# A change to a kernel

A Trainium2 kernel in raw Bass. Each change is traced through the code before it is run; then its result is given, and at the end why.

## The inputs

From the reference program:

~~~python
D_MODEL = 1024
BATCH = 1
SEQ = 256
DEPTH = 2
N_META = 16
BLOCK = 128
MLA_HEADS = 4
Q_LORA = 256
KV_LORA = 256
QK_NOPE = 128
QK_ROPE = 64
QK_HEAD = QK_NOPE + QK_ROPE
V_HEAD = 128
MLA_WIDTH = MLA_HEADS * V_HEAD
RET_HEADS = 4
RET_HEAD = 128
RET_WIDTH = RET_HEADS * RET_HEAD
MIX_WIDTH = MLA_WIDTH + RET_WIDTH
IN_SIZES = (Q_LORA, KV_LORA, QK_ROPE, RET_WIDTH, RET_WIDTH, RET_WIDTH, RET_WIDTH)
N_IN = sum(IN_SIZES)
D_FF = -(-(8 * D_MODEL) // (3 * 256)) * 256
ROPE_BASE = 10000.0
EPS = 1e-6
NEG_INF = -1e30
GRID_W = 64
CTX_LEN = 256
N_MIXERS = 3
N_POOL_LAYERS = len(range(0, DEPTH, N_MIXERS))
N_DIFF_LAYERS = len(range(1, DEPTH, N_MIXERS))
N_NAT_LAYERS = len(range(2, DEPTH, N_MIXERS))
D_FF_2 = ((8 * D_MODEL // 3 + 255) // 256) * 256
N_MOD = 9
POOL_WINDOWS = (2, 4, 8, 16)
POOL_GROUPS = len(POOL_WINDOWS)
POOL_GW = D_MODEL // POOL_GROUPS
DIFF_HEADS = 8
DIFF_HD = D_MODEL // DIFF_HEADS // 2
NAT_HEADS = 16
NAT_HD = D_MODEL // NAT_HEADS
def setup_inputs(seed=0):
    out = dict(first_inputs(seed))
    for name, value in second_inputs(seed + 1).items():
        if name != "x":
            out[name + "_2"] = value
    return out
def setup_inputs(seed=0):
    import zlib
    import numpy as np
    out = dict(_drawn_inputs(seed))
    spreads = {}
    factors = {'q_a_norm_g': 4.433,
     'q_norm_g': 4.878,
     'k_norm_g': 4.316,
     'mla_out_norm_g': 3.22,
     'ret_norm_g': 5.916,
     'ret_norm_b': 5.604,
     'ffn_norm_g': 3.307,
     'ada_b_2': 6.915,
     'pool_scale_2': 23.113,
     'diff_lam_2': 6.103,
     'diff_subln_g_2': 200.0,
     'ctx_2': 3.047,
     'norm_g_2': 4.728,
     'ffn_w_in_2': 2.729,
     'ffn_w_out_2': 2.731}
    for name, (base, spread) in spreads.items():
        noise = np.random.default_rng([zlib.crc32(name.encode()), seed]).standard_normal(out[name].shape)
        drawn = base * np.exp(spread * noise) if base else spread * noise
        out[name] = __import__('jax').numpy.asarray(drawn.astype(out[name].dtype))
    for name, factor in factors.items():
        out[name] = (out[name] * factor).astype(out[name].dtype)
    return out
~~~

## The kernel

This version passes the check below. Parts that the changes do not touch are left out, as marked.

~~~python
from contextlib import ExitStack
import numpy as np
import concourse.bass as bass
from concourse import mybir
F32 = mybir.dt.float32
F32R = mybir.dt.float32r
ALU = mybir.AluOpType
ACT = mybir.ActivationFunctionType
AX = mybir.AxisListType
P = 128
D = 1024
KT = D // P
DEPTH = 2
# ... lines 14 to 47 left out
B2 = DEPTH * L1_SLOTS
# ... lines 49 to 63 left out
NC_ = C_EPS + 2
# ... lines 65 to 108 left out
def build(nc, dram, out):
    ctx = ExitStack()
    with ctx:
# ... lines 112 to 133 left out
        tab = sb("tab", [P, NC_])
        vec1 = sb("vec1", [P, DEPTH * NV1])
# ... lines 136 to 142 left out
        mods = sb("mods", [P, DEPTH * MOD_T, 2])
        amul = sb("amul", [P, DEPTH * 3 * KT, 2])
        gcol = sb("gcol", [P, DEPTH * 3 * KT, 2])
# ... lines 146 to 197 left out
        mbt = ctx.enter_context(nc.psum_tensor("mbt", [P, 4, 512], F32))
        mb = [mbt[:, i, :] for i in range(4)]
# ... lines 200 to 226 left out
        mla_max, mla_nm, mla_exp, mla_inv, mla_turn, mla_pt, mla_o, mla_osq = (sem(n) for n in (
            "mla_max", "mla_nm", "mla_exp", "mla_inv", "mla_turn", "mla_pt", "mla_o", "mla_osq"))
        mla_s, mla_ss, mla_mean, mla_rcol, mla_f, mla_y, scale_ready = (sem(n) for n in (
            "mla_s", "mla_ss", "mla_mean", "mla_rcol", "mla_f", "mla_y", "scale_ready"))
        mla_ot, mo_hi, mo_lo = sem("mla_ot"), sem("mo_hi"), sem("mo_lo")
# ... lines 232 to 253 left out
        ident = tab[:, C_ID:C_ID + P]
        ones = tab[:, C_ONES:C_ONES + P]
        sel = [tab[:, C_SEL0:C_SEL0 + 1], tab[:, C_SEL1:C_SEL1 + 1]]
        eps = tab[:, C_EPS:C_EPS + 1]
# ... lines 258 to 306 left out
        def ada_phases():
# ... lines 308 to 315 left out
            assert it == DEPTH * MOD_T
            return r
        PHASES = ada_phases()
# ... lines 319 to 328 left out
        def turn_of(L, q):
            return 3 * L + m_tiles(L).index(q)
# ... lines 331 to 376 left out
        def _(sp):
# ... lines 378 to 384 left out
            sp.dma_start(tab[:, 0:C_CM], dram["tab"][:, 0:C_CM]).then_inc(tab_in, 16)
# ... lines 386 to 388 left out
            def rest(i):
                a = slice(REST[i], REST[i + 1])
                sp.dma_start(tab[:, a], dram["tab"][:, a]).then_inc(rest_in, 16)
# ... lines 392 to 405 left out
            for L in range(DEPTH):
# ... lines 407 to 458 left out
        def _(pool):
            nc.gpsimd.memset(mhalf[:, :], -0.5).then_inc(half_ready, 1)
            pool.wait_ge(half_ready, 1)
            def load_ada(f):
                for ph in range(4):
                    it, n, final, _ = PHASES[f, ph]
# ... lines 465 to 483 left out
            def rope(r0, k, item, n, ra, ready):
                tile, _, cc, _ = item
# ... lines 486 to 488 left out
                nc.gpsimd.tensor_tensor(ra[:, k % 2, :], tile, tab[:, cc:cc + n], ALU.mult).then_inc(rot_c, 1)
# ... lines 490 to 503 left out
            for L in range(DEPTH):
                base = L * L1_SLOTS
                norm(2 * L)
                if L == DEPTH - 1:
# ... lines 508 to 516 left out
                if L == DEPTH - 1:
# ... lines 518 to 520 left out
                if L == DEPTH - 1:
                    context_sum(range(4, 6))
                power(M_RET, 12, ret_mean, ret_rcol, L)
                if L == DEPTH - 1:
                    context_sum(range(6, KT))
                for q in m_tiles(L):
                    power(M_MLA + 4 * q, 4, mla_mean, mla_rcol, turn_of(L, q))
                norm(2 * L + 1)
                if L == DEPTH - 1:
# ... lines 530 to 546 left out
            def d_rotations(ks):
                for k in ks:
                    rope(DEPTH * ROPES1, k, rope2(k), SEQ, drot_a, lambda e, k=k: e.wait_ge(evac_done, done_at(rope2_slot(k))))
# ... lines 550 to 562 left out
        def _(pe):
            mm = nc.tensor.matmul
            def norm_sums(ni):
                tt = token_tiles(NORMS[ni][1])
                pe.wait_ge(sq_used, summed(ni) + KT - 1 + 2)
                for j, (t0, _, _) in enumerate(tt):
# ... lines 569 to 571 left out
                for j, (t0, _, _) in enumerate(tt):
# ... lines 573 to 581 left out
            def norm_rows(ni):
                tt = token_tiles(NORMS[ni][1])
                pe.wait_ge(rcol_ready, chain(ni) + 1)
                for j, (t0, c0, size) in enumerate(tt):
                    last = mm(mb[1][:, t0 + c0:t0 + c0 + size], rcol[:, j:j + 1].to_broadcast([P, P]), ident[:, c0:c0 + size],
                              start=True, stop=True)
                last.then_inc(row_ready, 1)
            def keep_clock(n, bank, x=None):
                x = tab[:, 0:T1] if x is None else x
                for _ in range(n):
                    mm(bank[:, 0:T1], x[:, 0:P], x, start=True, stop=True)
            def norm(ni):
                first, second, third = FILL[ni]
                if ni == 9:
                    tile_sums(ni)
                    keep_clock(second, mb[1])
                    norm_rows(ni)
                    keep_clock(third, mb[3])
                    return
                keep_clock(first, mb[1])
                norm_sums(ni)
                keep_clock(second, mb[1])
                norm_rows(ni)
                keep_clock(third, mb[0])
# ... lines 606 to 610 left out
            def context_rows():
                pe.wait_ge(cs_rcol, 1)
                for j in range(2):
                    last = mm(mb[3][:, j * P:(j + 1) * P], rcol[:, M_CTX + j:M_CTX + j + 1].to_broadcast([P, P]), ident,
# ... lines 615 to 632 left out
            def half_rows(ni, c):
                pe.wait_ge(hrcol_ready, half_chain(ni, c) + 1)
                for j in range(2):
                    last = mm(mb[1 + 2 * c][:, j * P:(j + 1) * P], rcol[:, 2 * c + j:2 * c + j + 1].to_broadcast([P, P]), ident,
# ... lines 637 to 681 left out
                pe.wait_ge(k_lo, EARLY_K.index(ni) + 1)
                pe.wait_ge(evac_done, free_at(2 * p))
                gemm_part(0, hi, lo, 1, range(0, 4), xc_ready, ctx_tiles(ni))
                norm_sums(ni)
                pe.wait_ge(lo_ready, done_at(2 * p))
                gemm_part(0, hi, lo, 1, range(4, KT), xc_ready, ctx_tiles(ni))
                pe.wait_ge(lo_ready, done_at(2 * p + 1))
                pe.wait_ge(evac_done, free_at(2 * p + 1))
                gemm_part(1, hi, lo, 1, range(0, 4), xc_ready, ctx_tiles(ni))
                norm_rows(ni)
                gemm_part(1, hi, lo, 1, range(4, KT), xc_ready, ctx_tiles(ni))
                for b in range(2):
                    gemm_part(b, hi, lo, 0, range(KT), xn_ready, ni * KT, True)
            def gemm_first(p, b, kt, mt, hi, lo, n, ready, r0, order=None, part=(True, True), wh=w_hi, wl=w_lo,
                           early=None):
                s = 2 * p + b
                if early is None:
                    pe.wait_ge(lo_ready, done_at(s))
                else:
                    pe.wait_ge(k_lo, early)
                pe.wait_ge(evac_done, free_at(s))
                order = order or list(range(kt))
                for i, k in enumerate(order):
                    first, final = part[0] and i == 0, part[1] and i == len(order) - 1
                    if early is not None and k == KT // 2:
                        pe.wait_ge(lo_ready, done_at(s))
                    pe.wait_ge(ready, r0 + i + 1)
                    for m in range(mt):
                        o = gp[b][m][:, 0:n]
                        j = m * kt + k
                        mm(o, wh[b][:, j, :], hi(k), start=first, stop=False)
                        mm(o, wh[b][:, j, :], lo(k), start=False, stop=False)
                        last = mm(o, wl[b][:, j, :], hi(k), start=False, stop=final)
                if part[1]:
                    last.then_inc(slot_done, 1)
            def gemm(p, b, kt, mt, hi, lo, n, ready=None, r0=0, early=None, thin=None, between=None, wh=w_hi, wl=w_lo):
                s = 2 * p + b
                if ready is not None:
                    pe.wait_ge(ready, r0 + kt - 2)
                if early is None:
                    pe.wait_ge(lo_ready, done_at(s))
                else:
                    pe.wait_ge(first_lo, early)
                pe.wait_ge(evac_done, free_at(s))
                for m in range(mt):
                    if m == 1 and early is not None:
                        pe.wait_ge(lo_ready, done_at(s))
                    if m == 1 and between is not None:
                        between()
                    o = gp[b][m][:, 0:n]
                    for k in range(kt):
                        if ready is not None and m == 0 and k >= kt - 2:
                            pe.wait_ge(ready, r0 + k + 1)
                        j = m * kt + k
                        mm(o, wh[b][:, j, :], hi(k), start=(k == 0), stop=False)
                        mm(o, wh[b][:, j, :], lo(k), start=False, stop=False)
                        last = mm(o, wl[b][:, j, :], hi(k), start=False, stop=(k == kt - 1))
                        if thin is not None and m == 0:
                            thin(k)
                last.then_inc(slot_done, 1)
            def xn(ni, n):
                a = slice(XN_AT[ni], XN_AT[ni] + n)
                return (lambda k: xn_hi[:, k, a]), (lambda k: xn_lo[:, k, a])
            def mid(f, n):
                a = slice(MID_AT[f], MID_AT[f] + n)
                return (lambda k: mid_hi[:, k, a]), (lambda k: mid_lo[:, k, a])
            def ffn(p0, f, xi, n, after, before=None):
                hi, lo = xn(xi, n)
                mh, ml = mid(f, n)
                for half, (up, cnt) in enumerate(((FF_A // 2, FF_A), (FF_B // 2, FF_B))):
                    if half == 0:
                        if after in HALVED:
                            gemm_pair_x(p0, after, hi, lo, xi * KT, False)
                            for b in range(2):
                                gemm_part(b, hi, lo, 1, range(KT), xc_ready, ctx_tiles(after), True)
                        elif after == CTX_NORM:
                            gemm_pair_ctx(p0, after, hi, lo)
                        elif after in LATE:
                            def late_rows():
                                norm_rows(after)
# ... lines 762 to 767 stand in the diff
                            gemm(p0, 1, KT, 2, hi, lo, n, between=late_rows, wh=up_hi[f], wl=up_lo[f])
                        else:
                            gemm_first(p0, 0, KT, 2, hi, lo, n, xn_ready, xi * KT)
                            gemm_first(p0, 1, KT, 2, hi, lo, n, xn_ready, xi * KT, early=EARLY_K.index(after) + 1)
                    with pe.Fori(1 - half, up) as i:
                        for b in range(2):
                            gemm(p0 + i, b, KT, 2, hi, lo, n, wh=up_hi[f], wl=up_lo[f])
                    p0 = p0 + up
                    halved = half == 1 and before in HALVED
                    with pe.Fori(0, KT // 2 - halved) as i:
                        for b in range(2):
                            gemm(p0 + i, b, cnt, 1, mh, ml, n, mid_ready, f * FF_T + (0 if half == 0 else FF_A))
                    p0 = p0 + KT // 2
                    if halved:
                        for b in range(2):
                            gemm_half(p0 - 1, b, cnt, 0, mh, ml, 0, half_done)
                        gemm_half(p0 - 1, 0, cnt, 1, mh, ml, 1, slot_done, 4, lambda: half_columns(before, 0))
                        gemm_half(p0 - 1, 1, cnt, 1, mh, ml, 1, slot_done, 0, lambda: half_rows(before, 0))
            def perm(r0, k, item, n, ready, bank):
                tile, cp, _, _ = item
                ready(pe)
                if k >= 2:
                    pe.wait_ge(rot_s, r0 + k - 1)
                mm(bank[:, 0:n], tab[:, cp:cp + P], tile, start=True, stop=True).then_inc(perm_ready, 1)
            def layer1(L):
                base = L * L1_SLOTS
                pl = L * (L1_SLOTS // 2)
                hi, lo = xn(2 * L, T1)
                gemm_first(pl, 0, KT, 2, hi, lo, T1, xn_ready, 2 * L * KT, early=EARLY_K.index(2 * L) + 1)
                if L == 0:
                    gemm_first(pl, 1, KT, 2, hi, lo, T1, xn_ready, 0, early=EARLY_K.index(SECOND) + 1)
                else:
                    gemm(pl, 1, KT, 2, hi, lo, T1, between=lambda: norm_sums(2 * L))
                def v_turn(r):
                    for j, (t0, tn_) in enumerate(MTOK if r else TOK):
                        for h in range(HEADS):
                            o, z = VT[j][0:tn_, h * P:(h + 1) * P], zv[:, h, t0:t0 + tn_]
                            if r:
                                last = nc.tensor.transpose(o, z, ident)
                            else:
                                last = mm(o, z, tab[:, C_CENTRE:C_CENTRE + P], start=True, stop=True)
                        last.then_inc(vt_ready, 1)
                def tile_gemm(i, j0, kt, hi, lo, ks=None, thin=None):
                    ks = ks or range(kt)
                    s = slot_base(L) + (sum(i > t for t in LAST_TILE))
                    if ks[0] == 0:
                        pe.wait_ge(lo_ready, done_at(s))
                        if i < 2:
                            pe.wait_ge(evac_done, done_at(base + S_RV))
                        else:
                            wait_evac(pe, L, i - 2)
                    o = gflat[i % 2][:, 0:T1]
                    for k in ks:
                        mm(o, w_hi[s % 2][:, j0 + k, :], hi(k), start=(k == 0), stop=False)
                        mm(o, w_hi[s % 2][:, j0 + k, :], lo(k), start=False, stop=False)
                        last = mm(o, w_lo[s % 2][:, j0 + k, :], hi(k), start=False, stop=(k == kt - 1))
                        if thin is not None:
                            thin(k)
                    if ks[-1] == kt - 1:
                        last.then_inc(slot_done if i in LAST_TILE else tile_done, 1)
                def rows(bank, c, tt, step):
                    for j, (t0, c0, size) in enumerate(tt):
                        r = rcol[:, c + j * step:c + j * step + 1].to_broadcast([P, P])
                        last = mm(bank[:, t0 + c0:t0 + c0 + size], r, ident[:, c0:c0 + size], start=True, stop=True)
                    return last
                if L == 0:
                    pe.wait_ge(tab_in, 16)
                    gemm(pl + 1, 0, KT, 2, hi, lo, T1, between=lambda: norm_sums(0))
                    norm_rows(0)
                else:
                    gemm(pl + 1, 0, KT, 2, hi, lo, T1, between=lambda: norm_rows(2 * L))
                lat_sums = [(j, t, k) for j in range(2) for t in range(len(TT1)) for k in range(LORA_T)]
                def lat_thin(k):
                    for j, t, i in lat_sums[2 * k:2 * k + 2]:
                        t0 = TT1[t][0]
                        last = mm(mb[0][:, 3 * j + t:3 * j + t + 1], qsq[:, 2 * j + i, t0:t0 + P], ones[:, 0:1],
                                  start=(i == 0), stop=(i == 1))
                        if (j, t, i) == lat_sums[-1]:
                            last.then_inc(lat_col, 1)
                pe.wait_ge(evac_done, done_at(base + 1))
# ... lines 848 to 861 left out
                    if h >= 2:
                        pe.wait_ge(rp_ready, L * HEADS + h - 1)
                    else:
                        pe.wait_ge(v_ready, L * 6 + 2 + h)
                    for j, (t0, tn_) in enumerate(TOK):
                        last = mm(RS[h % 2][0:tn_, RET_AT[j]:RET_AT[j] + T1 - t0], zk[:, h, t0:t0 + tn_], zq[:, h, t0:T1],
                                  start=True, stop=True)
                    last.then_inc(rs_ready, 1)
                def r_pv(h):
                    pe.wait_ge(rp_ready, L * HEADS + h + 1)
                    if h >= 2:
                        pe.wait_ge(ro_ready, L * HEADS + h - 1)
                    else:
                        pe.wait_ge(evac_done, done_at(base + S_RV + 1))
                    for j, (t0, tn_) in enumerate(TOK):
                        last = mm(RO[h % 2][:, t0:T1], v_ret[0:tn_, j, h * P:(h + 1) * P],
                                  ret_p[0:tn_, h % 2, RET_AT[j]:RET_AT[j] + T1 - t0], start=(j == 0), stop=(j == 2))
                    last.then_inc(rpv_done, 1)
                def gate(m, ks, thin=None):
                    tile_gemm(T_RG + m, 4 if m == 0 else 0, KT, hi, lo, ks, thin)
                def q_thin(k):
                    for i in range(2 * k, 2 * k + 2):
                        q, h = i // HEADS, i % HEADS
                        if q not in m_tiles(L):
                            continue
                        t0, tn_ = MTOK[q]
                        last = mm(mb[1][0:tn_, i:i + 1], qsq[:, h, t0:t0 + tn_], ones[:, 0:1], start=True, stop=True)
                        if i == 11:
                            last.then_inc(q_col, 1)
                def k_thin(k):
                    for i in range(2 * k, 2 * k + 2):
                        t0 = TT1[i // HEADS][0]
                        last = mm(mb[0][:, i:i + 1], ksq[:, i % HEADS, t0:t0 + P], ones[:, 0:1], start=True, stop=True)
                        if i == 11:
                            last.then_inc(k_col, 1)
                def r_thin(k):
                    for i in range(2 * k - 4, 2 * k - 2) if k >= 2 else ():
                        t0 = TT1[i // HEADS][0]
                        last = mm(RO[0][:, i:i + 1], sqb[:, i % HEADS, t0:t0 + P], ones[:, 0:1], start=True, stop=True)
                        if i == 11:
                            last.then_inc(ret_col, 1)
                first, second = range(0, KT // 2), range(KT // 2, KT)
                tile_gemm(T_KPE, 0, KT, hi, lo)
                pe.wait_ge(lat_t, L * 4 + 4)
                pe.wait_ge(late_scale, 4 * L + 4)
                v_turn(0)
                pe.wait_ge(lat_ready, L * 4 + LORA_T)
                for m in range(4):
                    q_gemm(T_Q + m, KT + m * LORA_T)
                r_scores(0)
                perm(L * ROPES1, 8, rope1(8), T1, lambda e: e.wait_ge(kpe_ready, 2 * L + 2), ROT2[0])
                for m in range(2):
                    q_gemm(T_Q + 4 + m, m * LORA_T)
                r_scores(1)
                pe.wait_ge(lat_ready, L * 4 + 4)
                kv_gemm(0, 4)
                r_pv(0)
                kv_gemm(1, 8)
                r_scores(2)
                r_pv(1)
                kv_gemm(2, 12)
                for k in (9, 10):
                    perm(L * ROPES1, k, rope1(k), T1, lambda e, k=k: e.wait_ge(qr_gain, L * 2 + k - 8), ROT2[k % 2])
                r_scores(3)
                kv_gemm(3, 0)
                r_pv(2)
                pe.wait_ge(rot_s, L * ROPES1 + 11)
                pe.wait_ge(qk_sq, L * 19 + 11)
                def qk_thin(k):
                    if k < 6:
                        q_thin(k)
                        return
                    pe.wait_ge(qk_sq, L * 19 + 19)
                    k_thin(k - 6)
                gate(0, first, qk_thin)
                r_pv(3)
                gate(0, second, qk_thin)
                gate(1, first, lambda k: k_thin(k + 2))
                wait_evac(pe, L, T_KV + 7)
                pe.wait_ge(rp_ready, L * HEADS + 4)
# ... lines 942 to 953 stand in the diff
                def m_scores(q):
                    t0, tn_ = MTOK[q]
                    end = t0 + tn_
                    if q == 2:
                        for pair in ((0, 1), (2, 3)):
                            for h in pair:
                                mm(mb[h][:, 0:end], qf[:, h, t0:end], kf[:, h, 0:end], start=True, stop=False)
                                mm(mb[h][:, t0:end], ident[:, :], tab[:, C_MASK:C_MASK + P], start=False, stop=False)
                            for h in pair:
                                r = slice(64 * (h % 2), 64 * (h % 2) + 64)
                                last = mm(mb[h][:, 0:end], qf[r, 4 + h // 2, t0:end], krp[r, h, 0:end], start=False, stop=True)
                        last.then_inc(mla_s, 1)
                        return
                    for h in range(HEADS):
                        o, w = (RO[1], 288 + 16 * h) if q == 0 else (RO[h // 2], 144 * (h % 2)) if q == 1 else (mb[h], 0)
                        a = o[0:tn_, w:w + end]
                        mm(a, qf[:, h, t0:end], kf[:, h, 0:end], start=True, stop=False)
                        mm(a, qf[:, 4 + h // 2, t0:end], krp[:, h, 0:end], start=False, stop=False)
                        last = mm(o[0:tn_, w + t0:w + end], ident[:, 0:tn_], tab[:, C_MASK:C_MASK + tn_], start=False, stop=True)
                    last.then_inc(mla_s, 1)
                def m_turn(q):
                    tn_ = MTOK[q][1]
                    pe.wait_ge(mla_exp, turn_of(L, q) + 1)
                    for j in range(q + 1):
                        t0, ks = MTOK[j]
                        for h in range(HEADS):
                            last = nc.tensor.transpose(mb[2 if q == 0 else j][0:ks, h * tn_:(h + 1) * tn_],
                                                       prob[q][0:tn_, h, t0:t0 + ks], ident[0:tn_, 0:tn_])
                    last.then_inc(mla_turn, 1)
                def m_pv(q):
                    tn_ = MTOK[q][1]
                    pe.wait_ge(mla_pt, turn_of(L, q) + 1)
                    for h in range(HEADS):
                        for j in range(q + 1):
                            ks = MTOK[j][1]
                            last = mm(MO[q][0:tn_, h * P:(h + 1) * P], turned[q][j][0:ks, h * tn_:(h + 1) * tn_],
                                      v_ret[0:ks, j, h * P:(h + 1) * P], start=(j == 0), stop=(j == q))
                    last.then_inc(mla_o, 1)
                def mo_turn(q):
                    tn_ = MTOK[q][1]
                    pe.wait_ge(mla_y, turn_of(L, q) + 1)
                    for h in range(HEADS):
                        last = nc.tensor.transpose(MO_T[q][h // 2][:, h * tn_:(h + 1) * tn_], mo[q][0:tn_, h * P:(h + 1) * P],
                                                   ident[0:tn_, 0:tn_])
                    last.then_inc(mla_ot, 1)
                pe.wait_ge(an_ready, L + 1)
                pe.wait_ge(rope_done, L * ROPES1 + 11)
                m_scores(2)
                gate(3, range(KT))
                pe.wait_ge(ret_rcol, L + 1)
                ret_rows((0, 1))
                wait_evac(pe, L, T_RG + 2)
                wait_evac(pe, L, T_RG + 3)
                ret_rows((2, 3))
                pe.wait_ge(ret_v, L * 4 + 2)
                if L == 0:
                    m_scores(0)
                m_scores(1)
                m_turn(2)
                c0, n = OUT_TOK[L]
                def hi(k):
                    at = (MO_AT if k < HEADS else Y_AT)[L] + c0
                    return (cn_hi if k < HEADS else xn_hi)[:, k, at:at + n]
                def lo(k):
                    at = (MO_AT if k < HEADS else Y_AT)[L] + c0
                    return (cn_lo if k < HEADS else xn_lo)[:, k, at:at + n]
                def out_part(b, ks):
                    s = 2 * (pl + S_OUT // 2) + b
                    pe.wait_ge(lo_ready, done_at(s))
                    pe.wait_ge(evac_done, free_at(s))
                    for k in ks:
                        if k >= HEADS and b == 0:
                            pe.wait_ge(y_ready, L * HEADS + k - HEADS + 1)
                        for m in range(2):
                            o = gp[b][m][:, 0:n]
                            j = m * KT + k
                            mm(o, w_hi[b][:, j, :], hi(k), start=(k == HEADS), stop=False)
                            mm(o, w_hi[b][:, j, :], lo(k), start=False, stop=False)
                            last = mm(o, w_lo[b][:, j, :], hi(k), start=False, stop=False)
                    return last
                def out_tokens(b, q):
                    first = MTOK[2][0] - c0
                    a = slice(0, n) if b == 1 else slice(first, n) if q == 2 else slice(0, first)
                    for k in range(HEADS):
                        if b == 0:
                            pe.wait_ge(mo_lo, HEADS * turn_of(L, q) + k + 1)
                        for m in range(2):
                            o = gp[b][m][:, a]
                            j = m * KT + k
                            mm(o, w_hi[b][:, j, :], hi(k)[:, a], start=False, stop=False)
                            mm(o, w_hi[b][:, j, :], lo(k)[:, a], start=False, stop=False)
# ... lines 1045 to 1050 stand in the diff
                m_turn(1)
                out_part(0, (6,))
                if L == 0:
# ... lines 1054 to 1066 stand in the diff
                gemm(pl + S_OUT // 2 + 1, 1, KT, 2, hi, lo, n)
                ffn(pl + S_FFN1 // 2, L, 2 * L + 1, n, 2 * L + 1)
            pe.wait_ge(tok_in[0], 16)
            keep_clock(START_FILL, mb[1], R[:, 0, 0:T1])
            for L in range(DEPTH):
                layer1(L)
            ffn(S_F2 // 2, 2, 4, T2, 4, 5)
            def mix_in(c, g):
                b = g // 2
                if c == 0:
                    pe.wait_ge(xn_ready, 5 * KT + 2 * g + 2)
                else:
                    pe.wait_ge(xc_ready, ctx_tiles(5) + 2 * g + 2)
                    pe.wait_ge(pool_res, 2 * g + 2)
                for j in range(2):
                    o = gflat[g][:, j * SEQ:(j + 1) * SEQ]
                    a = slice(c * SEQ + j * P, c * SEQ + (j + 1) * P)
                    for k in range(2):
                        t = slice(4 * (g % 2) + 2 * k, 4 * (g % 2) + 2 * k + 2)
                        wh = w_hi[b][:, t, :].rearrange("p m n -> p (m n)")
                        wl = w_lo[b][:, t, :].rearrange("p m n -> p (m n)")
                        mm(o, xn_hi[:, 2 * g + k, a], wh, start=(k == 0), stop=False)
                        mm(o, xn_lo[:, 2 * g + k, a], wh, start=False, stop=False)
                        last = mm(o, xn_hi[:, 2 * g + k, a], wl, start=False, stop=(k == 1))
                last.then_inc(slot_done if c == 1 and g % 2 == 1 else z_done, 1)
            def mix_out(c, g):
                pe.wait_ge(z_ready, 4 * c + g + 1)
                for m in range(2):
                    for j in range(2):
                        t0 = j * (SEQ - BAND)
                        band = tab[:, C_BAND + (2 * g + j) * BAND:C_BAND + (2 * g + j + 1) * BAND]
                        last = mm(gflat[g][:, m * SEQ + t0:m * SEQ + t0 + BAND], zp[:, g, j, m * P:(m + 1) * P], band,
                                  start=(j == 0), stop=(j == 1), skip_group_check=True)
                last.then_inc(pool_y, 1)
            def pool_sums(c, ks):
                for k in ks:
                    pe.wait_ge(pool_sq, c * KT + k + 1)
                    for j in range(2):
                        last = mm(mb[2 * j][:, 2 + c:3 + c], sqb[:, k % 4, j * P:(j + 1) * P], ones[:, 0:1],
                                  start=(k == 0), stop=(k == KT - 1))
                        if k == KT - 1:
                            last.then_inc(hcol_done, 1)
                    if k < KT - 1:
                        last.then_inc(pool_sq_used, 1)
            pe.wait_ge(lo_ready, done_at(S_POOL))
            pe.wait_ge(evac_done, free_at(S_POOL))
            mix_in(0, 0)
            half_columns(5, 1)
            mix_in(0, 1)
            mix_out(0, 0)
            pe.wait_ge(lo_ready, done_at(S_POOL + 1))
            pe.wait_ge(evac_done, free_at(S_POOL + 1))
            mix_in(0, 2)
            half_rows(5, 1)
            mix_out(0, 1)
            mix_in(0, 3)
            pool_sums(0, range(0, 2))
            mix_out(0, 2)
            mix_in(1, 0)
            pool_sums(0, range(2, 4))
            mix_out(0, 3)
            mix_in(1, 1)
            pool_sums(0, range(4, 6))
            mix_in(1, 2)
            pool_sums(0, range(6, KT))
            mix_out(1, 0)
            mix_in(1, 3)
            mix_out(1, 1)
            pool_sums(1, range(0, 2))
            mix_out(1, 2)
            half_rows(6, 0)
            keep_clock(7, mb[3])
            pool_sums(1, range(2, 4))
            mix_out(1, 3)
            pool_sums(1, range(4, 6))
            ffn(S_F3 // 2, 3, 6, T2, 6, 7)
            ffn(S_F4 // 2, 4, 7, T2, 7, 8)
            hq, lq = xn(8, SEQ)
            ha, la = xn(8, T2)
            gemm_pair_x(S_QKV // 2, 8, hq, lq, 8 * KT, True)
            r0 = DEPTH * ROPES1
# ... lines 1148 to 1218 left out
            def d_turn(u):
# ... lines 1220 to 1224 left out
                for j in range(4):
                    last = nc.tensor.transpose(mb[2][:, j * P:(j + 1) * P], dp[:, u % 2, 0, j * P:(j + 1) * P], ident)
# ... lines 1227 to 1237 left out
            def o_turned(g):
                pe.wait_ge(o_y, g + 1)
                for i in range(4):
                    last = nc.tensor.transpose(mb[2][:, i * P:(i + 1) * P], dy[:, i * P:(i + 1) * P], ident)
# ... lines 1242 to 1286 left out
        def _(act):
# ... lines 1288 to 1446 left out
            def layer1(L):
# ... lines 1448 to 1526 left out
                def m_exp(q):
                    t0, tn_ = MTOK[q]
                    end = t0 + tn_
                    act.wait_ge(mla_nm, 3 if L == 0 and q < 2 else turn_of(L, q) + 1)
# ... lines 1531 to 1535 left out
                    last.then_inc(mla_exp, 1)
                def m_pt(q):
                    tn_ = MTOK[q][1]
                    act.wait_ge(mla_turn, turn_of(L, q) + 1)
# ... lines 1540 to 1543 left out
                def m_square(q):
                    tn_ = MTOK[q][1]
                    act.wait_ge(mla_o, turn_of(L, q) + 1)
                    A(mosq[q][0:tn_, :], MO[q][0:tn_, :], ACT.Square).then_inc(mla_osq, 1)
                def m_hi(q):
                    t0, tn_ = MTOK[q]
                    at = MO_AT[L] + t0
                    act.wait_ge(mla_ot, turn_of(L, q) + 1)
# ... lines 1552 to 1563 left out
                if L == DEPTH - 1:
# ... lines 1565 to 1603 left out
            for L in range(DEPTH):
# ... lines 1605 to 1756 left out
        def _(dve):
# ... lines 1758 to 1802 left out
            def halved_end(p0, ni, gate, tiles):
                j = ended(ni)
                for b in range(2):
# ... lines 1806 to 1808 left out
                    V.scalar_tensor_tensor(r, gp[b][0][:, 0:SEQ], gcol[:, gate * KT + m, 0:1], r, ALU.mult, ALU.add)\
# ... lines 1810 to 1813 left out
                def context(b):
# ... lines 1815 to 1817 left out
                    V.scalar_tensor_tensor(r, gp[b][1][:, 0:SEQ], gcol[:, gate * KT + m, 1:2], r, ALU.mult, ALU.add)\
# ... lines 1819 to 1839 left out
            def scaled_half(ni, c, k):
                l, which = HALF_MOD[ni]
                t_sem, _, done, x0 = half_of(ni, c)
# ... lines 1843 to 1848 left out
            def lo_half(ni, c, k):
                l, which = HALF_MOD[ni]
                _, h_sem, done, x0 = half_of(ni, c)
# ... lines 1852 to 1902 left out
            def ffn(p0, f, n, residual, nxt, ni, gate=None, late=(), scaled_by=None):
# ... lines 1904 to 1914 left out
                for half, (up, cnt) in enumerate(((FF_A // 2, FF_A), (FF_B // 2, FF_B))):
# ... lines 1916 to 2011 left out
                    if half == 1 and ni in HALVED:
                        halved_end(p0, ni, gate, tiles)
# ... lines 2014 to 2105 left out
            def rope(r0, k, item, n, ra, rb, bank):
                tile, _, _, cs = item
                dve.wait_ge(perm_ready, perms_to(r0 // ROPES1, k) + 1 if r0 < DEPTH * ROPES1 else perms_to(DEPTH, 8) + k + 1)
                V.tensor_tensor(rb[:, k % 2, :], bank[:, 0:n], tab[:, cs:cs + n], ALU.mult).then_inc(rot_s, 1)
# ... lines 2110 to 2112 left out
            def rope_swapped(L, k):
                tile, _, _, cs = rope1(k)
                x = swapped1(k)
                dve.wait_ge(swap_in[(k // 2) % 2], 16 * (4 * L + 2 * (k // 4) + 2))
                V.tensor_tensor(x, x, tab[:, cs:cs + T1], ALU.mult).then_inc(rot_s, 1)
# ... lines 2118 to 2120 left out
            def layer1(L):
# ... lines 2122 to 2183 left out
                def decay(h):
# ... lines 2185 to 2187 left out
                    for j, (t0, tn_) in enumerate(TOK):
                        a = slice(RET_AT[j], RET_AT[j] + T1 - t0)
                        last = V.tensor_tensor(ret_p[0:tn_, h % 2, a], RS[h % 2][0:tn_, a],
                                               tab[0:tn_, C_DEC + h * T1:C_DEC + h * T1 + T1 - t0], ALU.mult)
# ... lines 2192 to 2259 left out
                def m_max(q):
                    tn_ = MTOK[q][1]
                    c = slice(4 * q, 4 * q + 4)
                    dve.wait_ge(mla_s, 3 if L == 0 and q < 2 else turn_of(L, q) + 1)
# ... lines 2264 to 2266 left out
                    dve.wait_ge(mla_max, turn_of(L, q) + 1)
# ... lines 2268 to 2270 left out
                def m_inverse(q):
                    tn_ = MTOK[q][1]
                    c = slice(4 * q, 4 * q + 4)
                    u = turn_of(L, q)
                    dve.wait_ge(mla_exp, u + 1)
# ... lines 2276 to 2279 left out
                def m_mean(q):
                    tn_ = MTOK[q][1]
                    c = slice(4 * q, 4 * q + 4)
                    u = turn_of(L, q)
# ... lines 2284 to 2292 left out
                def m_y(q):
                    tn_ = MTOK[q][1]
                    c = slice(4 * q, 4 * q + 4)
                    u = turn_of(L, q)
# ... lines 2297 to 2303 left out
                def m_lo(q):
                    t0, tn_ = MTOK[q]
                    a = slice(MO_AT[L] + t0, MO_AT[L] + t0 + tn_)
                    for h in range(HEADS):
                        dve.wait_ge(mo_hi, HEADS * turn_of(L, q) + (2 * (h // 2) + 2 if q else HEADS))
# ... lines 2309 to 2334 left out
                if L == DEPTH - 1:
# ... lines 2336 to 2353 left out
                if L == DEPTH - 1:
# ... lines 2355 to 2411 left out
            for L in range(DEPTH):
# ... lines 2413 to 2480 left out
            r0 = DEPTH * ROPES1
# ... lines 2482 to 2599 left out
def lay_out(a):
# ... lines 2601 to 2605 left out
    for l in range(DEPTH):
# ... lines 2607 to 2610 left out
        gate = slots(tiles_of(w[:, ret:]), 1)
# ... lines 2612 to 2616 left out
        mixc.append(np.concatenate([kv[3], gate[0]], axis=1))
        rg.append(gate[1:])
# ... lines 2619 to 2621 left out
    for l in range(DEPTH):
        ups.append(a["w_gate_up"][l])
        downs.append(a["w_down"][l])
    for l in range(DEPTH):
# ... lines 2626 to 2647 left out
    d["ada"] = np.concatenate([a["ada_w_2"][l].T.reshape(MOD_T, P, D) for l in range(DEPTH)])
    v1 = []
    for l in range(DEPTH):
# ... lines 2651 to 2663 left out
    d["tab"] = constant_tables()
# ... lines 2665 to 2675 left out
~~~

## The check

Each version is built for the chip and then run in the instruction-level simulator with its race detector on. The run must end, and the outputs must be finite and agree with the reference within bounds. A version can fail by a data race, a semaphore race, a deadlock, NaN or inf, wrong values, a read of memory that it has not written, or a refusal by the build. The simulator fills memory that was never written with NaN and refuses most reads of bytes that still belong to an earlier tile.

## Change 1, to the kernel above

~~~diff
--- before.py
+++ after.py
@@ -762,6 +762,7 @@
                                 if after == 2 * DEPTH - 1:
                                     context_rows()
                             gemm_first(p0, 0, KT, 2, hi, lo, n, xn_ready, xi * KT, wh=up_hi[f], wl=up_lo[f])
+                            keep_clock(2, mb[1])
                             norm_sums(after)
                             if after == 2 * DEPTH - 1:
                                 context_columns()
@@ -942,12 +943,13 @@
                 pe.wait_ge(q_mean, L + 1)
                 v_turn(1)
                 gate(1, second)
+                gate(2, range(2))
                 pe.wait_ge(k_rcol, L + 1)
                 pe.wait_ge(v_ready, L * 6 + 6)
                 for h in range(HEADS):
                     rows(mb[h], M_K + h, TT1, 4).then_inc(k_row, 1)
                 pe.wait_ge(osq_ready, L * HEADS + 4)
-                gate(2, range(KT), r_thin)
+                gate(2, range(2, KT), r_thin)
                 def ret_rows(hs):
                     for h in hs:
                         rows(gflat[(h + 2) % 4], M_RET + h, TT1, 4).then_inc(ret_row, 1)
@@ -1045,6 +1047,9 @@
                             last = mm(o, w_lo[b][:, j, :], hi(k)[:, a], start=False, stop=(q == 1 and k == HEADS - 1))
                     return last
                 out_part(0, (4, 5))
+                if L == DEPTH - 1:
+                    pe.wait_ge(mla_exp, turn_of(L, 2) + 1)
+                    keep_clock(2, mb[3])
                 m_pv(2)
                 if L == 0:
                     m_turn(0)
@@ -1054,13 +1059,17 @@
                     m_pv(0)
                 m_pv(1)
                 out_part(0, (7,))
-                mo_turn(2)
-                out_part(1, (4, 5))
                 if L == 0:
+                    mo_turn(2)
+                    out_part(1, (4, 5, 6))
                     mo_turn(0)
+                else:
+                    out_part(1, (4,))
+                    mo_turn(2)
+                    out_part(1, (5, 6))
                 out_tokens(0, 2)
                 mo_turn(1)
-                out_part(1, (6, 7))
+                out_part(1, (7,))
                 out_tokens(0, 1).then_inc(slot_done, 1)
                 out_tokens(1, 1).then_inc(slot_done, 1)
                 gemm(pl + S_OUT // 2 + 1, 0, KT, 2, hi, lo, n, early=L + 1)
~~~

### Trace

1. The diff, in order.
 - Hunk 1: in `ffn`, LATE branch, `keep_clock(2, mb[1])` after the first `gemm_first` and before `norm_sums(after)`. It writes `mb[1][:, 0:T1]` and reads `tab[:, 0:T1]`.
 - Hunk 2: `gate(2, range(KT), r_thin)` becomes `gate(2, range(2))` before the `k_rcol` and `v_ready` waits, and `gate(2, range(2, KT), r_thin)` after the `rows(mb[h], ...)` loop. It touches `gflat[i % 2]`, `mb[0..3]`, `RO[0]`, `lo_ready` and the evacuation waits.
 - Hunk 3: for L = 1, a wait on `mla_exp` and `keep_clock(2, mb[3])` before `m_pv(2)`.
 - Hunks 4 and 5: for L = 0, k = 6 of `out_part(1, ...)` joins (4, 5) before `mo_turn(0)`. For L = 1, `out_part(1, (4,))` precedes `mo_turn(2)` and (5, 6) follows it. The late call keeps only (7,).

2. Hunk 1: can another engine still be using `mb[1]`? The last attention writer printed is `m_turn(1)`, which fills `mb[0]` and `mb[1]`. ACT reads them in `m_pt(1)`, and `m_pv(1)` executes `pe.wait_ge(mla_pt, turn_of(L, q) + 1)`. `MO` or `MO_T` may also sit in `mb[1]`. Their readers are `m_square`, `m_y`, `m_hi` and `m_lo`. `mo_turn(1)` waits `mla_y`, and `out_tokens(0, 1)` waits `mo_lo, HEADS * turn_of(L, q) + k + 1`, up to 4·2+4 = 12 for L = 0 and 4·4+4 = 20 for L = 1, after every earlier turn. `m_lo` follows `mo_hi`. All these waits stand on PE before `ffn`.

3. Could the filler spoil column sums? It comes before `norm_sums(after)`, and `norm` has the same pattern: `keep_clock(first, mb[1])` then `norm_sums(ni)`. The later `norm_rows` writes `mb[1]` with `start=True`. The filler product is complete in itself. `tab` is already resident: L = 0 waits `tab_in` 16 long before. This is legal and its values are never read.

4. Hunk 2, accumulation. The first call has ks = 0, 1: `start=(k == 0)` opens the group on `gflat[(T_RG+2) % 2]`, and `ks[-1] == kt - 1` is 1 == 7, false, so there is no increment. The second call has ks = 2..7: `ks[0] == 0` is false, so no wait repeats; k = 7 carries `stop` and the single increment. Eight k values, each once; the semaphore count is unchanged.

5. Does `r_thin` lose a column? `range(2 * k - 4, 2 * k - 2) if k >= 2 else ()` gives nothing for k = 0, 1. k = 2 gives i = 0, 1; k = 4 gives 4, 5; k = 7 gives 10, 11 and the `ret_col` increment. All twelve remain, and all still after `osq_ready`.

6. Do the rows break the open group? The `rows` targets are `mb[0..3]`, while the gate is in a `gflat` bank. The Trainium skill's PSUM page says `first_mm` clears bits only in the bank and quadrants written, so the group survives matmuls in other banks. `VT` stays protected by the `v_ready` wait, still before the rows.

7. Can the earlier gate overwrite an unread bank? Gate 2 reuses gate 0's bank; `wait_evac(pe, L, i - 2)` travels with k = 0, as does `lo_ready, done_at(s)`. There is no race. Can it hang? PE now wants gate 0's evacuation and gate 2's low weights before issuing `k_row`. That hangs if a producer has queued either behind an instruction waiting for `k_row`. Those ACT, DVE and Pool lines are left out. Gate 0 was completed before `v_turn(1)`, whose evacuation is already needed before the rows. That favours the order for the evacuation; the low weights stay unseen.

8. Hunk 3: who uses `mb[3]`? `m_scores(2)` wrote scores in `mb[0..3]`; DVE takes the maximum and ACT the exponentials. The maximum precedes `mla_nm`, which precedes `mla_exp`, so the wait for turn 3, value 4, covers both readers. `m_turn(2)` writes only `mb[j]`, j = 0..2, so nothing unread sits in `mb[3]`. Scores for tile 1 are in `RO`, another pair of banks. If `MO[2]` is `mb[3]`, `m_pv(2)` begins each head with `start=True` afterwards. No conflict.

9. Hunks 4 and 5, sums in `gp[1][m]`. L = 0 order: 4, 5, 6, 7. L = 1: 4, 5, 6, 7. `start=(k == HEADS)` fires once, at 4; the stop comes in `out_tokens(1, 1)`. Is `xn_hi` ready for k = 6 with b = 1, where `y_ready` is not waited for? `out_part(0, (6,))` and `out_part(0, (7,))` have already waited up to L·4 + 4 on the same queue. This closes.

10. For L = 1, `out_part(1, (4,))` loses the earlier wait `mla_y` of `mo_turn(2)`. Could `MO[2]` be in a `gp[1]` bank? `gp[1]` banks appear to be `RO`: `ret_rows((0, 1))` uses `gflat[2]` and `gflat[3]`, and `ret_v` is awaited before `m_scores(1)` writes `RO`. Tile 1's scores are still live there when `m_pv(2)` runs, since `m_turn(1)` with its `mla_exp` wait comes later. So `MO[2]` cannot share them. The scores themselves are consumed by that wait before any `out_part(1, ...)`.

11. Could `MO_T` collide with the moved pieces? `mo_turn(2)`'s output was already live beside `out_part(1, (4, 5))` with no intervening read wait, and `mo_turn(1)` ran with that group open. Separate banks are implied for them. `mo_turn(0)` for L = 0 also ran with the group open.

12. Does L = 1 deadlock? `out_part(1, (4,))` waits `lo_ready, done_at(s)` and `evac_done, free_at(s)` before PE issues `mo_turn(2)`. If the odd slot's low part were queued behind `m_lo(2)`, there would be a cycle through `mla_ot`, `mo_hi` and `lo_ready`. The queue lines are left out. The printed code shows no such edge, and the L = 0 branch keeps `mo_turn(2)` first.

13. Weighing: banks, flags, increments and operand lifetimes all close. The riskiest access is the `mb[3]` filler, closed by the `mla_exp` wait; the residual danger is a queue cycle from step 7 or 12, which no printed line establishes. The forecast is a pass, with deadlock as the main alternative.

Verdict before the run: it passes the check (chance of passing: 77 in 100).

### Result

The version passed the check.

## Why change 1 passed

A near version failed with a data race:

~~~text
PsumBankConflict: PSUM bank conflict (core 0): Activation READ(mbt) and the earlier PE WRITE(mbt) both use PSUM bank 5, partitions 0-31, and nothing orders them: the earlier instruction is PE instruction #858 and engine Activation is only synchronized with PE instructions through #844.
Prior Instruction I-2762 :  PE Matmult out=[dt.float32@mbt_set+768:[[2048, 128], [1, 256]]] in=[dt.float32@tab_set:[[4676, 128], [1, 256]], dt.float32@tab_set:[[4676, 128], [1, 128]]] start_tensor_calc=True stop_tensor_calc=True tile_size=(128, 128) tile_position=(0, 0) 
[cut]
~~~

From that version to this one:

~~~diff
--- before.py
+++ after.py
@@ -1060,13 +1060,15 @@
                 m_pv(1)
                 out_part(0, (7,))
-                mo_turn(2)
-                out_part(1, (4, 5))
                 if L == 0:
-                    for _ in range(2):
-                        mm(mb[1][:, 2 * P:4 * P], ident, tab[:, 0:2 * P], start=True, stop=True)
+                    mo_turn(2)
+                    out_part(1, (4, 5, 6))
                     mo_turn(0)
+                else:
+                    out_part(1, (4,))
+                    mo_turn(2)
+                    out_part(1, (5, 6))
                 out_tokens(0, 2)
                 mo_turn(1)
-                out_part(1, (6, 7))
+                out_part(1, (7,))
                 out_tokens(0, 1).then_inc(slot_done, 1)
                 out_tokens(1, 1).then_inc(slot_done, 1)
~~~

The easiest place to break is a filler matmul into an `mbt` bank that another engine still reads. The rule, from the message and the PSUM skill page, is that two engines' accesses to one bank and quadrant need an order even at disjoint columns.

In the near version, for L = 0, two matmuls wrote `mb[1][:, 2 * P:4 * P]` after `mo_turn(2)` and `out_part(1, (4, 5))`, with no wait on the reader. Offset 768 is 512 + 256, so it is `mb[1]`, the message's bank 5. Activation was synchronized only through PE #844, and the filler was #858. `out_part(1, (4, 5))` issues 2·2·3 = 12 matmuls. If only matmuls and transposes are numbered, #844 is the last transpose of `mo_turn(2)` and #858 the second filler. The reader is then likely `m_hi(2)` on `MO_T`; its definition is left out and the message does not name the line.

This version fills that gap with k = 6 of `out_part(1, ...)`, which writes `gp[1][m]`.

Its own fillers have waits. `keep_clock(2, mb[3])` follows `pe.wait_ge(mla_exp, turn_of(L, 2) + 1)`, already met by `m_turn(2)`. `keep_clock(2, mb[1])` in `ffn` follows `pe.wait_ge(mo_lo, HEADS * turn_of(L, q) + k + 1)` of `out_tokens(0, 1)`, and `m_lo` waits for `mo_hi`.

The trace in hindsight. The forecast was right. Step 2 decided it: the `mo_lo` waits, up to 12 and 20, precede the `mb[1]` filler. Steps 8 and 9 close the `mb[3]` filler and the moved sums; 4·L + 4 on `y_ready` recounts.

Steps 1 and 9 are false in "Hunks 4 and 5": the diff has four hunks, and the reordering is all in the fourth.

Steps 7 and 12 left queue cycles open on unprinted lines; the simulator run settles that it ends there. Steps 10 and 11 inferred the places of `MO` and `MO_T`, whose definitions are left out; the run reported no conflict in them. The pass is no proof for the chip.

To carry over. When a filler matmul is added only to keep TensorE busy, check for a PE wait that covers the last read of its PSUM bank by every other engine, even at other columns of that bank.
